# A change to a kernel

A Trainium2 kernel in raw Bass. Each change is traced through the code before it is run; then its result is given, and at the end why.

## The inputs

From the reference program:

~~~python
D_MODEL = 1024
BATCH = 1
SEQ = 512
DEPTH = 1
DEC_BATCH = 8
DEC_SEQ = 1
PAST_LEN = 4096
PAGE_SIZE = 128
D_RNN = D_MODEL
RG_BLOCKS = 8
RG_BW = D_RNN // RG_BLOCKS
CONV_W = 4
RG_C = 8.0
M_HEADS = 4
M_DK = D_MODEL // M_HEADS
M_DV = D_MODEL // M_HEADS
D_M = M_HEADS * M_DV
MLSTM_CHUNK = 128
D_FF = ((8 * D_MODEL // 3) + 255) // 256 * 256
N_MOD = 9
N_IN = D_RNN + 2 * M_HEADS * M_DK + 2 * D_M + 2 * M_HEADS + 2 * D_MODEL
EPS = 1e-6
kernel_name = 'griffin_mlstm_macaron_adaln_step'
~~~

The reference program's inputs, by name, type and shape:

~~~text
x_prompt: float32 [1, 512, 1024]
x_sample: float32 [8, 1, 1024]
state_conv: float32 [1, 8, 3, 1024]
state_rg_h: float32 [1, 8, 1024]
state_C: float32 [1, 8, 4, 256, 256]
state_n: float32 [1, 8, 4, 256]
state_m: float32 [1, 8, 4]
c_prompt: float32 [1, 1024]
c_sample: float32 [8, 1024]
w_ada: float32 [1, 1024, 9216]
b_ada: float32 [1, 9216]
g_norm1: float32 [1, 1024]
w_ff1_in: float32 [1, 1024, 5632]
w_ff1_out: float32 [1, 2816, 1024]
g_norm2: float32 [1, 1024]
w_in: float32 [1, 1024, 7176]
conv_w: float32 [1, 4, 1024]
conv_b: float32 [1, 1024]
w_rg_a: float32 [1, 8, 128, 128]
b_rg_a: float32 [1, 1024]
w_rg_i: float32 [1, 8, 128, 128]
b_rg_i: float32 [1, 1024]
rg_lambda: float32 [1, 1024]
b_ig: float32 [1, 4]
b_fg: float32 [1, 4]
w_br_a: float32 [1, 1024, 1024]
w_br_b: float32 [1, 1024, 1024]
w_out: float32 [1, 1024, 1024]
g_norm3: float32 [1, 1024]
w_ff2_in: float32 [1, 1024, 5632]
w_ff2_out: float32 [1, 2816, 1024]
g_final: float32 [1024]
~~~

## The kernel

This version passes the check below. Parts that the changes do not touch are left out, as marked.

~~~python
from contextlib import ExitStack
import numpy as np
import concourse.bass as bass
from concourse import mybir
from concourse.alu_op_type import AluOpType as ALU
F32 = mybir.dt.float32
F32R = mybir.dt.float32r
ACT = mybir.ActivationFunctionType
P = 128
D = 1024
KT = D // P
NP_ = 512
NB = 8
T = NP_ + NB
HALF = T // 2
D_FF = 2816
FT = D_FF // P
HEADS = 4
DT = 2
HD = DT * P
CH = NP_ // P
CONV_W = 4
NMOD = 9
EPS = 1e-6
QSCALE = HD ** -0.5
NEG = -1e30
# ... lines 27 to 34 stand in the diff
MIX = [("gates", 0)]
for _p, _key in enumerate([("q", 0), ("q", 1), ("k", 0), ("k", 1)]):
# ... lines 37 to 40 left out
EARLY = 4
# ... lines 42 to 50 left out
_at = MIX.index(("gb", 0))
MIX[_at:_at] = [("o", DT * (HEADS - 2)), ("o", DT * (HEADS - 2) + 1)]
for _j in range(KT):
# ... lines 54 to 61 stand in the diff
C_END = C_FFO2 + 3 * KT
T_FFI1 = 0
T_FFO1 = T_FFI1 + 2 * FT
T_MIX = T_FFO1 + KT
T_FFI2 = T_MIX + NMIX
# ... lines 67 to 86 left out
for _h in range(HEADS):
    _groups = head_jobs(_h)
    if _h + 1 < HEADS:
        _places = [MIX.index((w, DT * (_h + 1) + i)) for w in "qkv" for i in range(2)]
    else:
        _places = [MIX.index(("o", DT * _h - 2)), MIX.index(("o", DT * _h - 1))]
        _places += [MIX.index(("gb", j)) for j in range(EARLY)]
# ... lines 94 to 102 stand in the diff
    for _key in AFTER[_i]:
        JOB[_key] = M_MIX + len(JOB)
M_NORM3 = M_MIX + len(JOB)
M_NORM4 = M_NORM3 + 2
S_XN1 = 0
S_HID1 = S_XN1 + 1 + KT
S_XN2 = S_HID1 + FT
S_HA = S_XN2 + 1 + KT
S_HB = S_HA + KT
# ... lines 112 to 117 stand in the diff
          gate_b, st_conv, st_h, st_C, st_n, st_m,
          yT, o_convp, o_convs, o_h, o_Cp, o_Cs, o_ns, o_m):
    ctx = ExitStack()
    with ctx:
        def sb(name, shape, dt=F32, stack=ctx):
            return stack.enter_context(nc.sbuf_tensor(name, shape, dt))
        def sem(name):
            return ctx.enter_context(nc.semaphore(name))
        x = sb("x", [P, KT, T])
        xn_h = sb("xn_h", [P, KT, T], F32R)
        xn_l = sb("xn_l", [P, KT, T], F32R)
# ... lines 129 to 138 stand in the diff
        gb_t = sb("gb_t", [P, 1])
        eps_t = sb("eps_t", [P, 1])
# ... lines 141 to 144 left out
        tb = [sb(f"tb{i}", [P, T]) for i in range(4)]
        ssq = sb("ssq", [P, T])
        rstd = ssq
# ... lines 148 to 164 stand in the diff
        hb_l = sb("hb_l", [P, KT, T], F32R, mix_stack)
        row_i = sb("row_i", [HEADS, T], F32, mix_stack)
        row_f = sb("row_f", [HEADS, T], F32, mix_stack)
        row_m = sb("row_m", [HEADS, T], F32, mix_stack)
        heads_stack = ExitStack()
        q_0 = sb("q_0", [P, DT, T], F32, heads_stack)
        k_0 = sb("k_0", [P, DT, T], F32, heads_stack)
        rg_stack = ExitStack()
        rg_u = [sb(f"rg_u{i}", [P, T], F32, rg_stack) for i in range(2)]
# ... lines 174 to 181 stand in the diff
        mg_h = sb("mg_h", [P, KT, T], F32R, mg_stack)
        mg_l = sb("mg_l", [P, KT, T], F32R, mg_stack)
        mg_stack.close()
# ... lines 185 to 198 left out
        heads_stack.close()
        mix_stack.close()
        n_cs, n_ho = KT * (CONV_W - 1) * NB, KT * (NB + 1)
        convs = ssq[:, 0:n_cs].rearrange("p (k j b) -> p k j b", k=KT, j=CONV_W - 1)
        hout = ssq[:, n_cs:n_cs + n_ho].rearrange("p (k n) -> p k n", k=KT)
# ... lines 204 to 210 stand in the diff
            return ap.rearrange("p (h n) -> p h n", h=2)
        def slot_view(t):
            return big[t % 2][:, :, 0:HALF]
        raw_in = [sem(f"raw_in{i}") for i in range(RING)]
        w_hi_ready = sem("w_hi_ready")
        w_lo_ready = sem("w_lo_ready")
        chunk_done = sem("chunk_done")
        evac = [sem(f"evac{i}") for i in range(2)]
        job_done = sem("job_done")
        taken = [sem(f"taken{i}") for i in range(BANKS)]
# ... lines 221 to 228 stand in the diff
        small_in = sem("small_in")
        cs_ready = sem("cs_ready")
        sq_ready = sem("sq_ready")
        ssq_ready = sem("ssq_ready")
        x_ready = sem("x_ready")
        std_ready = sem("std_ready")
# ... lines 235 to 237 left out
        rg_in = sem("rg_in")
# ... lines 239 to 265 left out
        def wait_evac(eng, t):
            eng.wait_ge(evac[t % 2], t // 2 + 1)
        def wait_taken(eng, m):
# ... lines 269 to 309 stand in the diff
            pool.wait_ge(sel0, 3)
            nc.gpsimd.affine_select(out=ident[:, :], in_=ident[:, :], compare_op=ALU.not_equal, fill=1.0,
                                    base=0, pattern=[[-1, P]], channel_multiplier=1).then_inc(const_ready, 1)
            nc.gpsimd.affine_select(out=maskneg[:, :], in_=maskneg[:, :], compare_op=ALU.is_ge, fill=NEG,
                                    base=0, pattern=[[1, P]], channel_multiplier=-1).then_inc(const_ready, 1)
            nc.gpsimd.affine_select(out=sel[:, :, :], in_=sel[:, :, :], compare_op=ALU.not_equal, fill=1.0,
                                    base=0, pattern=[[-1, HEADS], [0, P]], channel_multiplier=1
# ... lines 317 to 330 stand in the diff
            pool.dma_start(sth[:, :, :], st_h).then_inc(rg_in, 16)
            def load_state(n):
                if n >= 4:
                    pool.wait_ge(c_out[n % 4], 16 * (n // 4))
                pool.dma_start(cst_c[:, n % 4, :, :], st_C[n].rearrange("p (d e) -> p d e", d=DT)
# ... lines 336 to 368 left out
        def _(pe):
            def product(c, c_expr, t, t_half, xh, xl, k0, n, first=True, last=True, ready=None):
                pe.wait_ge(w_lo_ready, c_expr + 1)
                if first and not (isinstance(t_half, int) and t_half == 0):
                    pe.wait_ge(evac[t % 2], t_half)
                out = big[t % 2]
                wh, wl = w_h[c % RING], w_l[c % RING]
                for i in range(n):
                    if ready is not None:
                        pe.wait_ge(lo_ready, ready(k0 + i))
                    w = slice(i * P, (i + 1) * P)
                    for s, (a, b) in enumerate(((wh, xh), (wh, xl), (wl, xh))):
                        for hf in range(2):
                            ins = nc.tensor.matmul(out[:, hf, 0:HALF], a[:, w],
                                                   b[:, k0 + i, hf * HALF:(hf + 1) * HALF],
                                                   start=first and i == 0 and s == 0,
                                                   stop=last and i == n - 1 and s == 2)
                ins.then_inc(chunk_done, 1)
            def job(m):
# ... lines 388 to 429 stand in the diff
                    for jj in range(2):
                        for k, (k0, n) in enumerate(FFO_CHUNKS):
# ... lines 432 to 444 stand in the diff
                m = JOB[key]
                out = job(m)
                h = a
                if kind in ("rga", "rgi"):
                    pe.wait_ge(rg_in, 16 * 7)
                    pe.wait_ge(conv_done, a + 1)
                    ins = nc.tensor.matmul(out[:, 0:HALF], wrg[:, 0 if kind == "rga" else 1, a, :],
                                           rg_u[a % 2][:, b * HALF:(b + 1) * HALF], start=True, stop=True)
                elif kind == "aT":
                    pe.wait_ge(rows_ready, 1)
                    for c in range(CH):
                        ins = nc.tensor.transpose(out[:, c * HEADS:(c + 1) * HEADS],
                                                  row_i[0:HEADS, c * P:(c + 1) * P], ident[0:HEADS, 0:HEADS])
                elif kind == "srow":
                    pe.wait_ge(row_exp, 1)
                    for hh in range(HEADS):
                        ins = nc.tensor.matmul(out[:, hh * 3 * NB:(hh + 1) * 3 * NB], sel[:, hh, :],
                                               rs[:, :, :].rearrange("h a b -> h (a b)"), start=True, stop=True)
                elif kind in ("kT", "vT"):
                    src = k_t[h % 2] if kind == "kT" else v_t
                    wait_evac(pe, T_OF[kind[0], DT * h + b])
                    for c in range(CH):
                        ins = nc.tensor.transpose(out[:, c * P:(c + 1) * P], src[:, b, c * P:(c + 1) * P],
                                                  ident[:, :])
                elif kind == "Bt":
                    ins = nc.tensor.matmul(out[:, 0:NP_], sel[:, h, :], row_f[:, 0:NP_], start=True, stop=True)
                elif kind == "em":
                    ins = nc.tensor.matmul(out[:, 0:NP_], sel[:, h, :], row_m[:, 0:NP_], start=True, stop=True)
                elif kind == "S":
                    for dt in range(DT):
                        ins = nc.tensor.matmul(out[:, b * P:NP_], k_t[h % 2][:, dt, b * P:(b + 1) * P],
                                               q_t[h % 2][:, dt, b * P:NP_], start=dt == 0, stop=dt == DT - 1)
                elif kind in ("den", "num"):
                    for c in range(CH):
# ... lines 479 to 482 left out
                        ins = nc.tensor.matmul(out[:, c * P:NP_], lhs, dmat[:, c, c * P:NP_],
# ... lines 484 to 489 left out
                elif kind == "sm":
# ... lines 491 to 496 left out
                    for bb in range(4):
                        n = h * NB + 4 * b + bb
                        pe.wait_ge(c_in[n % 4], 16 * (n // 4 + 1))
                        for et in range(DT):
                            col = 2 * NB + et * 4 + bb
                            for dt in range(DT):
                                ins = nc.tensor.matmul(out[:, col:col + 1],
# ... lines 504 to 506 left out
                elif kind == "V":
                    pe.wait_ge(prod_ready, 2 * (h + 1))
                    for bb in range(2):
                        for et in range(DT):
                            v_col = sm[:, 2, et, 2 * b + bb:2 * b + bb + 1]
                            ins = nc.tensor.matmul(out[:, bb * HD + et * P:bb * HD + (et + 1) * P],
                                                   v_col.broadcast_to([P, P]), ident[:, :],
                                                   start=True, stop=True)
                ins.then_inc(job_done, 1)
            for i, (what, j) in enumerate(MIX):
                if what == "bra":
                    xh, xl, base = hb_h, hb_l, S_HA
                elif what == "brb":
                    xh, xl, base = hb_h, hb_l, S_HB
                elif what == "out":
                    xh, xl, base = mg_h, mg_l, S_MG
                else:
                    xh, xl, base = xn_h, xn_l, S_XN2 + 1
                t = T_MIX + i
                product(C_MIX + i, C_MIX + i, t, t // 2, xh, xl, 0, KT,
                        ready=(lambda kt: base + kt + 1) if i == 0 or (j == 0 and what in ("bra", "brb", "out"))
                        else None)
# ... lines 529 to 535 stand in the diff
            A = nc.scalar.activation
            own = [0]
            def link(ins):
                own[0] += 1
                ins.then_inc(ach, 1)
                act.wait_ge(ach, own[0])
            def split(c, c_expr, need, width=KT * P):
                act.wait_ge(raw_in[c % RING], need)
                if not isinstance(c_expr, int) or c_expr >= RING:
                    act.wait_ge(chunk_done, c_expr - (RING - 1))
                A(w_h[c % RING][:, 0:width], raw[:, c % RING, 0:width], ACT.Copy).then_inc(w_hi_ready, 1)
            def arrivals(c):
                return 16 * (c // RING + 1)
            def high(s, out, src):
                act.wait_ge(src_ready, sources(s) + 1)
                A(out, src, ACT.Copy).then_inc(hi_ready, 1)
            def squares(n, kt):
                if not isinstance(n, int) or n >= 1:
                    act.wait_ge(ssq_ready, n)
# ... lines 555 to 561 stand in the diff
                root(m)
                high(s_base, xn_h[:, :, NP_:T], ys[:, :, :])
                act.wait_ge(gain_ready, index + 1)
                for kt in range(KT):
                    act.wait_ge(nrm_ready, index * KT + kt + 1)
                    if kt >= 2:
                        act.wait_ge(lo_ready, s_base + kt)
# ... lines 569 to 596 stand in the diff
                            c = co + 3 * jj + k + LEAD
                            if isinstance(i, int) and i * 6 + c >= C_END:
                                continue
                            split(c, i * 6 + c, i * (16 * 6 // RING) + arrivals(c), FFO_CHUNKS[(k + LEAD) % 3][1] * P)
                        act.wait_ge(x_ready, i * 2 + (x_base + jj + 1))
                        squares(i * 2 + (sq_base + jj), i * 2 + jj)
# ... lines 603 to 624 stand in the diff
                for j in pair:
                    p = j % 2
                    for dst, kind, bias in ((rg_r, "rga", V_BA), (rg_i, "rgi", V_BI)):
                        for hf in range(2):
# ... lines 629 to 631 left out
                for j in pair:
# ... lines 633 to 635 left out
                    A(rg_a[p][:, :], rg_r[p][:, :], ACT.Exp, scale=c8[:, 0, j:j + 1]).then_inc(rg_ra, 1)
                    act.wait_ge(rg_ra, 2 * j + 1)
                    A(rg_r[p][:, :], rg_r[p][:, :], ACT.Tanh, scale=c8[:, 1, j:j + 1]).then_inc(rg_ra, 1)
                for j in pair:
                    act.wait_ge(rg_w, j + 1)
                    A(rg_v[j % 2][:, :], rg_v[j % 2][:, :], ACT.Sqrt).then_inc(rg_sq, 1)
            def small_job(key):
                kind, h, b = key
                m = JOB[key]
                src = bank[m % BANKS]
# ... lines 646 to 650 left out
                elif kind == "vT":
                    take(key, vtok[:, :, b * P:(b + 1) * P], src[:, :].rearrange("p (c f) -> p c f", c=CH), ACT.Copy)
                    if b == 1:
# ... lines 654 to 658 left out
                        for c in range(CH):
                            A(dmat[:, c, c * P:(c + 1) * P], tb[3][:, c * P:(c + 1) * P], ACT.Exp).then_inc(d_ready, 1)
                elif kind == "em":
                    if h:
                        act.wait_ge(cp_out, 16 * DT * h)
                    take(key, tb[1][:, 0:NP_], src[:, 0:NP_], ACT.Exp, scale=-1.0)
# ... lines 665 to 671 stand in the diff
                          scale=rsb[:, h, 1, 4 * b + bb:4 * b + bb + 1]).then_inc(c_scaled, 1)
            for i, (what, j) in enumerate(MIX):
                c = C_MIX + i + LEAD
                split(c, c, arrivals(c))
                t = T_MIX + i
                act.wait_ge(chunk_done, C_MIX + i + 1)
                src = slot_view(t)
                e = evac[t % 2]
                if what == "gates":
                    act.wait_ge(rg_in, 16 * 7)
                    A(two(row_i[:, :]), big[t % 2][0:HEADS, :, 0:HALF], ACT.Identity,
                      bias=gb_t[0:HEADS, :]).then_inc(ach, 1)
                    own[0] += 1
                    act.wait_ge(ach, own[0])
                    A(two(row_f[:, :]), big[t % 2][32:32 + HEADS, :, 0:HALF], ACT.Identity,
                      bias=gb_t[32:32 + HEADS, :]).then_inc(e, 1)
# ... lines 688 to 703 left out
                elif what in ("ga", "gb", "o"):
# ... lines 705 to 711 left out
                    A(two(tb[0 if what != "o" else 2][:, :]), src, ACT.Sigmoid).then_inc(e, 1)
# ... lines 713 to 721 left out
                if (what, j) == ("ga", 1):
                    act.wait_ge(f_abs, 1)
                    A(tb[3][0:HEADS, :], tb[3][0:HEADS, :], ACT.Exp, scale=-1.0).then_inc(f_exp, 1)
                elif (what, j) == ("ga", 2):
                    act.wait_ge(row_arg, 1)
                    A(rs[:, :, :], rs[:, :, :], ACT.Exp).then_inc(row_exp, 1)
                for key in AFTER[i]:
# ... lines 729 to 735 stand in the diff
            V = nc.vector
            own = [0]
            def link(ins):
                own[0] += 1
                ins.then_inc(dch, 1)
                dve.wait_ge(dch, own[0])
            def split(c, c_expr, width=KT * P):
                dve.wait_ge(w_hi_ready, c_expr + 1)
                V.tensor_tensor(w_l[c % RING][:, 0:width], raw[:, c % RING, 0:width],
                                w_h[c % RING][:, 0:width], ALU.subtract).then_inc(w_lo_ready, 1)
            def low(s, out, src, hi):
                dve.wait_ge(hi_ready, s + 1)
                V.tensor_tensor(out, src, hi, ALU.subtract).then_inc(lo_ready, 1)
            def add_squares(n, first):
                dve.wait_ge(sq_ready, n + 1)
                if first:
                    V.tensor_copy(ssq[:, :], tb[2][:, :]).then_inc(ssq_ready, 1)
# ... lines 753 to 764 stand in the diff
                        wait_taken(dve, m)
                V.scalar_tensor_tensor(gain[:, :, :], mod[:, scale * KT:(scale + 1) * KT, :], 1.0,
                                       vec[:, g, :].unsqueeze(2).broadcast_to([P, KT, NB + 1]),
                                       ALU.add, ALU.mult).then_inc(gain_ready, 1)
                dve.wait_ge(gain_ready, index + 1)
            def inverse_root(m):
                for hf in range(2):
                    wait_taken(dve, m + hf)
                    s = slice(hf * HALF, (hf + 1) * HALF)
                    link(V.reciprocal(rstd[:, s], rstd[:, s]))
            def norm(index, m, shift, s_base):
# ... lines 776 to 779 left out
                V.tensor_tensor(ys[:, :, :], ys[:, :, :], mod[:, shift * KT:(shift + 1) * KT, 1:],
                                ALU.add).then_inc(src_ready, 1)
# ... lines 782 to 793 left out
            def add_gated(t, kt, gate, ready_count):
                big_t = big[t % 2]
                V.scalar_tensor_tensor(x[:, kt, 0:HALF], big_t[:, 0, 0:HALF], mod[:, gate, 0:1],
                                       x[:, kt, 0:HALF], ALU.mult, ALU.add)
                V.scalar_tensor_tensor(x[:, kt, HALF:NP_], big_t[:, 1, 0:NP_ - HALF], mod[:, gate, 0:1],
                                       x[:, kt, HALF:NP_], ALU.mult, ALU.add)
                V.tensor_tensor(tmp8[:, :], big_t[:, 1, NP_ - HALF:HALF], mod[:, gate, 1:],
# ... lines 801 to 832 stand in the diff
                link(V.memset(ssq[:, :], 0.0))
                def turn(i):
                    for jj in range(2):
                        for k in range(3):
                            c = co + 3 * jj + k + LEAD
                            if isinstance(i, int) and i * 6 + c >= C_END:
                                continue
                            split(c, i * 6 + c, FFO_CHUNKS[(k + LEAD) % 3][1] * P)
                        dve.wait_ge(chunk_done, i * 6 + (co + 3 * jj + 3))
                        add_gated(to + jj, i * 2 + jj, i * 2 + (jj + gate), i + ((to + jj) // 2 + 1))
                        add_squares(i * 2 + (sq_base + jj), False)
                with dve.Fori(0, KT // 2 - 1) as i:
                    turn(i)
                turn(KT // 2 - 1)
            def log1p_times2z(z, z2, p):
                link(V.tensor_tensor(z2, z, z, ALU.mult))
                link(V.tensor_scalar(p, z2, 1.0 / 19, None, ALU.mult))
                for n in range(17, 1, -2):
# ... lines 851 to 866 stand in the diff
            V.scalar_tensor_tensor(sp[:, 0, :], lam, -1.0, lam, ALU.mult, ALU.max).then_inc(sp_abs, 1)
            for p in range(2):
                V.memset(rg_x[p][:, 0:CONV_W - 1], 0.0)
# ... lines 870 to 878 left out
            def conv(j):
# ... lines 880 to 882 left out
                if j == 0:
                    dve.wait_ge(rg_in, 16 * 7)
# ... lines 885 to 942 left out
            def sample_products(h):
# ... lines 944 to 957 left out
                V.tensor_tensor(stn[:, h, :, :], stn[:, h, :, :], kd[:, :, :], ALU.add).then_inc(states_ready, 1)
            def sample_outputs(h):
# ... lines 960 to 967 left out
                for et in range(DT):
# ... lines 969 to 971 left out
                    link(V.tensor_tensor(num, num, sv, ALU.add))
                    link(V.tensor_tensor(hm[:, et, NP_:T], num, den, ALU.mult))
            def small_job(key):
                kind, h, b = key
# ... lines 976 to 982 stand in the diff
                    V.tensor_copy(aT[:, :, :], src[:, 0:CH * HEADS].rearrange("p (c h) -> p c h", c=CH)
                                  ).then_inc(free, 1)
                elif kind == "srow":
                    done()
                    V.tensor_copy(rsb[:, :, :, :], src[:, 0:HEADS * 3 * NB].rearrange("p (h a b) -> p h a b", h=HEADS, a=3)
                                  ).then_inc(free, 1)
                elif kind == "Bt":
# ... lines 990 to 995 left out
                    V.tensor_copy(tb[0][:, 0:NP_], src[:, 0:NP_]).then_inc(free, 1)
# ... lines 997 to 1049 left out
            for i, (what, j) in enumerate(MIX):
# ... lines 1051 to 1062 left out
                elif what == "brb":
# ... lines 1064 to 1069 left out
                    gate = sgb[j] if j < EARLY else tb[0][:, :]
                    V.tensor_tensor(two(tb[1][:, :]), two(gate), slot_view(t), ALU.mult).then_inc(evac[t % 2], 1)
                    wait_evac(dve, t)
                    V.tensor_tensor(tb[1][:, :], tb[1][:, :], ma[:, j, :], ALU.add).then_inc(src_ready, 1)
                    low(S_MG + j, mg_l[:, j, :], tb[1][:, :], mg_h[:, j, :])
                elif what == "o":
                    wait_evac(dve, t)
                    V.tensor_tensor(hm[:, j % DT, :], hm[:, j % DT, :], tb[2][:, :], ALU.mult).then_inc(src_ready, 1)
                    low(S_HB + j, hb_l[:, j, :], hm[:, j % DT, :], hb_h[:, j, :])
                elif what == "out":
                    dve.wait_ge(chunk_done, C_MIX + i + 1)
# ... lines 1081 to 1086 left out
                for jj in RG_AT.get(i, ()):
                    rg_weight(jj)
# ... lines 1089 to 1095 stand in the diff
                    dve.wait_ge(y_out[kt % 2], 16 * (kt // 2))
                V.scalar_tensor_tensor(tb[2 + kt % 2][:, :], x[:, kt, :], vec[:, V_GF, kt:kt + 1], rstd[:, :],
# ... lines 1098 to 1135 left out
    gate_b = np.zeros((P, 1), f32)
    gate_b[0:HEADS, 0] = g["b_ig"][0]
    gate_b[32:32 + HEADS, 0] = g["b_fg"][0]
    vecs = np.stack([g["g_norm1"][0], g["g_norm2"][0], g["g_norm3"][0], g["g_final"], g["conv_b"][0],
                     g["b_rg_a"][0], g["b_rg_i"][0], g["rg_lambda"][0]])
# ... lines 1141 to 1143 left out
        "w_ada": _tiles(g["w_ada"][0]),
        "b_ada": np.ascontiguousarray(g["b_ada"][0].reshape(NMOD * KT, P).T),
        "ff1_in": up(g["w_ff1_in"][0]),
        "ff1_out": _tiles(g["w_ff1_out"][0]),
        "w_mix": w_mix,
        "ff2_in": up(g["w_ff2_in"][0]),
        "ff2_out": _tiles(g["w_ff2_out"][0]),
# ... lines 1151 to 1181 left out
    n_p = np.ascontiguousarray(cp[None, None, :, :, HD])
# ... lines 1183 to 1189 left out
~~~

## The check

Each version is built for the chip and then run in the instruction-level simulator with its race detector on. The run must end, and the outputs must be finite and agree with the reference within bounds. A version can fail by a data race, a semaphore race, a deadlock, NaN or inf, wrong values, a read of memory that it has not written, or a refusal by the build. The simulator fills memory that was never written with NaN and refuses most reads of bytes that still belong to an earlier tile. The race detector takes semaphore waits and drains, with what follows from them, as order. Queue order serves between TensorE's matmuls and transposes, except in the row-tile case below; on another engine it does not order a compute instruction's write after an earlier compute instruction's read, whatever the distance. It also counts as data races, when nothing orders them, two engines on one PSUM bank and 32-partition quadrant, reads included; two matmuls from different row tiles of one tiling mode into one bank and quadrant; and two Pool instructions in which different Q7 cores both read or both write the same 16 partitions, the cores being counted from each operand's start partition. A wait on an engine's compute instruction covers its earlier compute instructions. Most reads of SBUF or PSUM bytes last written under another tensor's name are refused, padding included.

## Change 1, to the kernel above

~~~diff
--- before.py
+++ after.py
@@ -27,8 +27,12 @@
 RING = 3
 LEAD = 2
 BANKS = 4
-ADA_FIRST = 16
-FFI_LOOPS, FFI_BODY = 7, 6
+ADA_FIRST = 2 * KT + 1
+UP1 = "PMPMPMPMM"
+UP2 = "PPPPPP"
+UP1_LOOPS, UP2_LOOPS = 2 * FT // 4, 2 * FT // 6
+SQ_FROM = 6
+MOD_JOBS = (0, 0, 1, 2, 3)
 FFO_CHUNKS = ((0, 8), (8, 8), (16, 6))
 (SH1, SC1, GA1, SH2, SC2, GA2, SH3, SC3, GA3) = range(NMOD)
 (V_G1, V_G2, V_G3, V_GF, V_CB, V_BA, V_BI, V_LAM, NVEC) = range(9)
@@ -54,8 +58,8 @@
     MIX += [("gb", _j)] * (_j >= EARLY) + [("brb", _j)]
 MIX += [("out", _j) for _j in range(KT)]
 NMIX = len(MIX)
-C_FFI1 = 0
-C_FFO1 = C_FFI1 + 2 * FT
+C_FFI1 = ADA_FIRST
+C_FFO1 = C_FFI1 + len(UP1) * UP1_LOOPS
 C_MIX = C_FFO1 + 3 * KT
 C_FFI2 = C_MIX + NMIX
 C_FFO2 = C_FFI2 + 2 * FT
@@ -94,9 +98,9 @@
     for _p, _g in zip(_places, _groups):
         AFTER[_p] += _g
 M_ADA0 = 0
-M_NORM1 = M_ADA0 + ADA_FIRST // 2
+M_NORM1 = M_ADA0 + (ADA_FIRST + 1) // 2
 M_ADA1 = M_NORM1 + 2
-M_NORM2 = M_ADA1 + FFI_LOOPS * 4
+M_NORM2 = M_ADA1 + UP1_LOOPS * BANKS
 M_MIX = M_NORM2 + 2
 JOB = {}
 for _i in range(-1, NMIX):
@@ -112,6 +116,8 @@
 S_MG = S_HB + KT
 S_XN3 = S_MG + KT
 S_HID2 = S_XN3 + 1 + KT
+def computed(m):
+    return m + 1 - (M_NORM1 - M_ADA0) - (M_NORM2 - M_ADA1) * (m >= M_NORM2)
 def sources(s):
     return s - FT * (s >= S_XN2) - FT * (s > S_HID2)
 def build(nc, xT, cT, w_ada, b_ada, ff1_in, ff1_out, w_mix, ff2_in, ff2_out, vecs, conv_w, w_rg,
@@ -129,10 +135,17 @@
         raw = sb("raw", [P, RING, KT * P])
         w_h = [sb(f"w_h{i}", [P, KT * P], F32R) for i in range(RING)]
         w_l = [sb(f"w_l{i}", [P, KT * P], F32R) for i in range(RING)]
-        ada = sb("ada", [P, 2, KT * P])
-        cs = sb("cs", [P, KT, NB + 1])
+        cst_c = sb("cst_c", [P, 4, DT, HD])
+        cs_stack = ExitStack()
+        cs = sb("cs", [P, KT, NB + 1], F32, cs_stack)
+        cs_hl = sb("cs_hl", [P, KT, 2 * (NB + 1)], F32R, cs_stack)
+        badat = sb("badat", [P, NMOD * KT], F32, cs_stack)
+        cs_stack.close()
+        stc = sb("stc", [P, KT, CONV_W - 1, NB])
+        sth = sb("sth", [P, KT, NB])
+        rs = sb("rs", [HEADS, 3, NB])
+        rsb = sb("rsb", [P, HEADS, 3, NB])
         mod = sb("mod", [P, NMOD * KT, NB + 1])
-        badat = sb("badat", [P, NMOD * KT])
         gain = sb("gain", [P, KT, NB + 1])
         vec = sb("vec", [P, NVEC, KT])
         cw = sb("cw", [P, KT, CONV_W])
@@ -148,17 +161,12 @@
         ys = sb("ys", [P, KT, NB])
         tmp8 = sb("tmp8", [P, NB])
         aT = sb("aT", [P, CH, HEADS])
-        rs = sb("rs", [HEADS, 3, NB])
-        rsb = sb("rsb", [P, HEADS, 3, NB])
         stn = sb("stn", [P, HEADS, DT, NB])
         stm = sb("stm", [HEADS, NB])
         hid_stack = ExitStack()
         hid_h = sb("hid_h", [P, FT, T], F32R, hid_stack)
         hid_l = sb("hid_l", [P, FT, T], F32R, hid_stack)
         hid_stack.close()
-        pre_stack = ExitStack()
-        ada_pre = sb("ada_pre", [P, ADA_FIRST, KT * P], F32, pre_stack)
-        pre_stack.close()
         mix_stack = ExitStack()
         ma = sb("ma", [P, KT, T], F32, mix_stack)
         hb_h = sb("hb_h", [P, KT, T], F32R, mix_stack)
@@ -174,8 +182,6 @@
         rg_x = [sb(f"rg_x{i}", [P, CONV_W - 1 + T], F32, rg_stack) for i in range(2)]
         rg_r, rg_i, rg_a, rg_v = ([sb(f"rg_{n}{i}", [P, T], F32, rg_stack) for i in range(2)] for n in "riav")
         wrg = sb("wrg", [P, 2, KT, P], F32, rg_stack)
-        stc = sb("stc", [P, KT, CONV_W - 1, NB], F32, rg_stack)
-        sth = sb("sth", [P, KT, NB], F32, rg_stack)
         c8 = sb("c8", [P, 2, KT], F32, rg_stack)
         rg_stack.close()
         mg_stack = ExitStack()
@@ -204,7 +210,6 @@
         convp = ssq[:, n_cs + n_ho:n_cs + n_ho + KT * (CONV_W - 1)].rearrange("p (k j) -> p k j", k=KT)
         sp = ssq[:, T - 4 * KT:T].rearrange("p (a k) -> p a k", a=4)
         cst = tb[1][:, 0:DT * (HD + 1)].rearrange("p (d e) -> p d e", d=DT)
-        cst_c = ada[:, :, :].rearrange("p a (b d e) -> p (a b) d e", b=2, d=DT)
         big = [ctx.enter_context(nc.psum_tensor(f"big{i}", [P, 2, 512], F32)) for i in range(2)]
         bank = [ctx.enter_context(nc.psum_tensor(f"bank{i}", [P, 512], F32)) for i in range(BANKS)]
         def two(ap):
@@ -221,8 +226,6 @@
         src_ready = sem("src_ready")
         hi_ready = sem("hi_ready")
         lo_ready = sem("lo_ready")
-        pre_in = [sem(f"pre_in{i}") for i in range(4)]
-        ada_in = [sem(f"ada_in{i}") for i in range(2)]
         const_ready = sem("const_ready")
         sel0 = sem("sel0")
         x_in = sem("x_in")
@@ -269,41 +272,39 @@
             eng.wait_ge(taken[m % BANKS], m // BANKS + 1)
         @block.sync
         def _(sp_):
-            sp_.dma_start(x[:, 0:KT // 2, :], xT[:, 0:KT // 2, :]).then_inc(x_in, 16)
-            sp_.dma_start(x[:, KT // 2:, :], xT[:, KT // 2:, :]).then_inc(x_in, 16)
-            for n in range(4):
-                tiles = slice(n * ADA_FIRST // 4, (n + 1) * ADA_FIRST // 4)
-                sp_.dma_start(ada_pre[:, tiles, :], w_ada[tiles].rearrange("t p f -> p t f")).then_inc(pre_in[n], 16)
             def load(c_static, c_expr, src, width=KT * P):
                 if not isinstance(c_expr, int) or c_expr >= RING:
                     sp_.wait_ge(w_lo_ready, c_expr - (RING - 1))
                 sp_.dma_start(raw[:, c_static % RING, 0:width], src).then_inc(raw_in[c_static % RING], 16)
-            def load_ffn(base, w_i, w_o):
-                for k in range(FFI_BODY):
-                    load(base + k, base + k, w_i[k])
-                with sp_.Fori(1, FFI_LOOPS) as i:
-                    for k in range(FFI_BODY):
-                        load(base + k, i * FFI_BODY + (base + k), w_i[i * FFI_BODY + k])
-                for k in range(FFI_LOOPS * FFI_BODY, 2 * FT):
-                    load(base + k, base + k, w_i[k])
-                base += 2 * FT
+            def load_ffn(base, pattern, loops, w_i, w_o):
+                n_p, n_m = pattern.count("P"), pattern.count("M")
+                with sp_.Fori(0, loops) as i:
+                    for k, kind in enumerate(pattern):
+                        before = pattern[:k].count(kind)
+                        src = w_i[i * n_p + before] if kind == "P" else w_ada[i * n_m + (ADA_FIRST + before)]
+                        load(base + k, i * len(pattern) + (base + k), src)
+                base += loops * len(pattern)
+                for n in range(loops * n_p, 2 * FT):
+                    load(base, base, w_i[n])
+                    base += 1
                 with sp_.Fori(0, KT) as i:
                     for k, (k0, n) in enumerate(FFO_CHUNKS):
                         load(base + k, i * 3 + (base + k), w_o[i, :, k0 * P:(k0 + n) * P], n * P)
-            load_ffn(C_FFI1, ff1_in, ff1_out)
+            sp_.dma_start(cs[:, :, :], cT).then_inc(small_in, 16)
+            for c in range(ADA_FIRST):
+                if c == RING:
+                    sp_.dma_start(badat[:, :], b_ada).then_inc(small_in, 16)
+                    sp_.dma_start(vec[:, :, :], vecs).then_inc(small_in, 16)
+                load(c, c, w_ada[c])
+            load_ffn(C_FFI1, UP1, UP1_LOOPS, ff1_in, ff1_out)
             with sp_.Fori(0, NMIX // RING) as i:
                 for k in range(RING):
                     load(C_MIX + k, i * RING + (C_MIX + k), w_mix[i * RING + k])
             for k in range(NMIX // RING * RING, NMIX):
                 load(C_MIX + k, C_MIX + k, w_mix[k])
-            load_ffn(C_FFI2, ff2_in, ff2_out)
+            load_ffn(C_FFI2, UP2, UP2_LOOPS, ff2_in, ff2_out)
         @block.gpsimd
         def _(pool):
-            pool.dma_start(cs[:, :, :], cT).then_inc(small_in, 16)
-            pool.dma_start(badat[:, :], b_ada).then_inc(small_in, 16)
-            pool.dma_start(vec[:, :, :], vecs).then_inc(small_in, 16)
-            for t in range(2):
-                pool.dma_start(ada[:, t, :], w_ada[ADA_FIRST + t]).then_inc(ada_in[t], 16)
             nc.gpsimd.memset(ident[:, :], 0.0).then_inc(sel0, 1)
             nc.gpsimd.memset(maskneg[:, :], 0.0).then_inc(sel0, 1)
             nc.gpsimd.memset(sel[:, :, :], 0.0).then_inc(sel0, 1)
@@ -317,14 +318,6 @@
                                     ).then_inc(const_ready, 1)
             nc.gpsimd.memset(ones[:, :], 1.0).then_inc(const_ready, 1)
             nc.gpsimd.memset(eps_t[:, :], EPS).then_inc(const_ready, 1)
-            with pool.Fori(1, FFI_LOOPS * 4) as q:
-                pool.wait_ge(job_done, q + M_ADA1)
-                for t in range(2):
-                    pool.dma_start(ada[:, t, :], w_ada[q * 2 + (ADA_FIRST + t)]).then_inc(ada_in[t], 16)
-            pool.dma_start(cw[:, :, :], conv_w).then_inc(rg_in, 16)
-            pool.dma_start(gb_t[:, :], gate_b).then_inc(rg_in, 16)
-            pool.dma_start(stn[:, :, :, :], st_n).then_inc(rg_in, 16)
-            pool.dma_start(stm[:, :], st_m).then_inc(rg_in, 16)
             pool.wait_ge(chunk_done, C_MIX)
             pool.dma_start(wrg[:, :, :, :], w_rg).then_inc(rg_in, 16)
             pool.dma_start(stc[:, :, :, :], st_conv).then_inc(rg_in, 16)
@@ -388,42 +381,50 @@
                 if m >= BANKS:
                     pe.wait_ge(taken[m % BANKS], m // BANKS)
                 return bank[m % BANKS]
-            def modulation(out, weights, q16=None):
-                for t in range(2):
-                    if q16 is not None:
-                        pe.wait_ge(ada_in[t], q16)
-                    for kt in range(KT):
-                        ins = nc.tensor.matmul(out[:, t * (NB + 1):(t + 1) * (NB + 1)],
-                                               weights[:, t, kt * P:(kt + 1) * P], cs[:, kt, :],
-                                               start=kt == 0, stop=kt == KT - 1)
-                ins.then_inc(job_done, 1)
+            def modulation(c, c_expr, out):
+                pe.wait_ge(w_lo_ready, c_expr + 1)
+                for kt in range(KT):
+                    for s, w in enumerate((w_h[c % RING], w_l[c % RING])):
+                        ins = nc.tensor.matmul(out, w[:, kt * P:(kt + 1) * P], cs_hl[:, kt, :],
+                                               start=kt == 0 and s == 0, stop=kt == KT - 1 and s == 1)
+                ins.then_inc(chunk_done, 1)
+            def mod_columns(n):
+                return slice(n * 2 * (NB + 1), (n + 1) * 2 * (NB + 1))
             def norm_sums(m, ssq_count):
                 pe.wait_ge(ssq_ready, ssq_count)
                 for hf in range(2):
                     b = job(m + hf)
                     nc.tensor.matmul(b[:, 0:HALF], ones[:, :], ssq[:, hf * HALF:(hf + 1) * HALF],
                                      start=True, stop=True).then_inc(job_done, 1)
-            def ffn(cb, tbase, s_xn, s_hid, with_ada):
+            def ffn(cb, tbase, pattern, loops, s_xn, s_hid):
                 def xn_split(kt):
                     return s_xn + 2 + kt
+                n_p = pattern.count("P")
                 def turn(i):
-                    for k in range(FFI_BODY):
-                        product(cb + k, i * FFI_BODY + (cb + k), tbase + k,
-                                i * (FFI_BODY // 2) + (tbase + k) // 2, xn_h, xn_l, 0, KT,
-                                ready=xn_split if k == 0 else None)
-                        if with_ada and k in (0, 1, 3, 4):
-                            n = (0, 1, 3, 4).index(k)
-                            m = M_ADA1 + n
-                            pe.wait_ge(taken[m % BANKS], i + m // BANKS)
-                            modulation(bank[m % BANKS], ada, i * (4 * 16) + 16 * (n + 1))
-                first = 1 if cb == 0 else 0
+                    n = a = 0
+                    for k, kind in enumerate(pattern):
+                        c = cb + k
+                        if kind == "P":
+                            t = tbase + n
+                            product(c, i * len(pattern) + c, t, i * (n_p // 2) + t // 2, xn_h, xn_l, 0, KT,
+                                    ready=xn_split if k == 0 else None)
+                            n += 1
+                        else:
+                            m = M_ADA1 + MOD_JOBS[a]
+                            first = MOD_JOBS.index(MOD_JOBS[a])
+                            if a == first:
+                                pe.wait_ge(taken[m % BANKS], i + m // BANKS)
+                            modulation(c, i * len(pattern) + c, bank[m % BANKS][:, mod_columns(a - first)])
+                            a += 1
+                first = 1 if tbase == 0 else 0
                 if first:
                     turn(0)
-                with pe.Fori(first, FFI_LOOPS) as i:
+                with pe.Fori(first, loops) as i:
                     turn(i)
-                for k in range(FFI_LOOPS * FFI_BODY, 2 * FT):
-                    product(cb + k, cb + k, tbase + k, (tbase + k) // 2, xn_h, xn_l, 0, KT)
-                cb += 2 * FT
+                cb += loops * len(pattern)
+                for n in range(loops * n_p, 2 * FT):
+                    product(cb, cb, tbase + n, (tbase + n) // 2, xn_h, xn_l, 0, KT)
+                    cb += 1
                 tbase += 2 * FT
                 pe.wait_ge(lo_ready, s_hid + FT - 1)
                 with pe.Fori(0, KT // 2) as i:
@@ -432,13 +433,12 @@
                             product(cb + 3 * jj + k, i * 6 + (cb + 3 * jj + k), tbase + jj,
                                     i + (tbase + jj) // 2, hid_h, hid_l, k0, n, first=k == 0, last=k == 2,
                                     ready=(lambda kt: s_hid + FT) if k == 2 and jj == 0 else None)
+            pe.wait_ge(cs_ready, 3)
+            for c in range(ADA_FIRST):
+                modulation(c, c, job(M_ADA0 + c // 2)[:, mod_columns(c % 2)])
             pe.wait_ge(const_ready, 5)
-            pe.wait_ge(cs_ready, 1)
-            for q in range(ADA_FIRST // 2):
-                pe.wait_ge(pre_in[q // 2], 16)
-                modulation(job(M_ADA0 + q), ada_pre[:, 2 * q:2 * q + 2, :])
             norm_sums(M_NORM1, KT)
-            ffn(C_FFI1, T_FFI1, S_XN1, S_HID1, True)
+            ffn(C_FFI1, T_FFI1, UP1, UP1_LOOPS, S_XN1, S_HID1)
             norm_sums(M_NORM2, 2 * KT)
             def small_job(key):
                 kind, a, b = key
@@ -529,7 +529,7 @@
                 for key in AFTER[i]:
                     small_job(key)
             norm_sums(M_NORM3, 3 * KT)
-            ffn(C_FFI2, T_FFI2, S_XN3, S_HID2, False)
+            ffn(C_FFI2, T_FFI2, UP2, UP2_LOOPS, S_XN3, S_HID2)
             norm_sums(M_NORM4, 4 * KT)
         @block.scalar
         def _(act):
@@ -555,7 +555,7 @@
                 A(tb[2][:, :], x[:, kt, :], ACT.Square).then_inc(sq_ready, 1)
             def root(m):
                 for hf in range(2):
-                    act.wait_ge(job_done, m + hf + 1)
+                    act.wait_ge(job_done, computed(m + hf))
                     A(rstd[:, hf * HALF:(hf + 1) * HALF], bank[(m + hf) % BANKS][:, 0:HALF], ACT.Sqrt,
                       bias=eps_t[:, :], scale=1.0 / D).then_inc(taken[(m + hf) % BANKS], 1)
             def norm(index, m, shift, s_base):
@@ -569,28 +569,26 @@
                     A(tb[2 + kt % 2][:, 0:NP_], tb[kt % 2][:, 0:NP_], ACT.Identity,
                       bias=mod[:, shift * KT + kt, 0:1], scale=gain[:, kt, 0:1]).then_inc(src_ready, 1)
                     high(s_base + 1 + kt, xn_h[:, kt, 0:NP_], tb[2 + kt % 2][:, 0:NP_])
-            def ffn(cb, tbase, s_hid, sq_base, x_base):
-                def step(k, i, peeled):
-                    off = 0 if peeled else i * FFI_BODY
-                    third = 0 if peeled else i * (FFI_BODY // 2)
-                    c = cb + k + LEAD
-                    split(c, off + c, arrivals(c) + (0 if peeled else i * (16 * FFI_BODY // RING)))
-                    t = tbase + k
-                    if k % 2 == 0:
-                        act.wait_ge(chunk_done, off + (cb + k + 1))
+            def ffn(cb, tbase, pattern, loops, s_hid, sq_base, x_base):
+                n_p = pattern.count("P")
+                def step(c, t, i, kind):
+                    after = i * len(pattern)
+                    split(c + LEAD, after + (c + LEAD),
+                          i * (16 * len(pattern) // RING) + arrivals(c + LEAD))
+                    if kind == "P" and t % 2 == tbase % 2:
+                        act.wait_ge(chunk_done, after + (c + 1))
                         A(two(tb[0][:, :]), slot_view(t), ACT.Silu).then_inc(evac[t % 2], 1)
-                    else:
-                        act.wait_ge(evac[t % 2], third + (t // 2 + 1))
-                        A(hid_h[:, third + k // 2, :], tb[1][:, :], ACT.Copy).then_inc(hi_ready, 1)
-                first = 1 if cb == 0 else 0
-                for k in range(FFI_BODY * first):
-                    step(k, 0, True)
-                with act.Fori(first, FFI_LOOPS) as i:
-                    for k in range(FFI_BODY):
-                        step(k, i, False)
-                for k in range(FFI_LOOPS * FFI_BODY, 2 * FT):
-                    step(k, 0, True)
-                co = cb + 2 * FT
+                    elif kind == "P":
+                        act.wait_ge(evac[t % 2], i * (n_p // 2) + (t // 2 + 1))
+                        A(hid_h[:, i * (n_p // 2) + (t - tbase) // 2, :], tb[1][:, :], ACT.Copy).then_inc(hi_ready, 1)
+                with act.Fori(0, loops) as i:
+                    for k, kind in enumerate(pattern):
+                        step(cb + k, tbase + pattern[:k].count("P"), i, kind)
+                cb += loops * len(pattern)
+                for n in range(loops * n_p, 2 * FT):
+                    step(cb, tbase + n, 0, "P")
+                    cb += 1
+                co = cb
                 def turn(i):
                     for jj in range(2):
                         for k in range(3):
@@ -603,22 +601,28 @@
                 with act.Fori(0, KT // 2 - 1) as i:
                     turn(i)
                 turn(KT // 2 - 1)
-            act.wait_ge(small_in, 16 * 3)
+            for n in range(2):
+                tiles = slice(n * KT // 2, (n + 1) * KT // 2)
+                act.dma_start(x[:, tiles, :], xT[:, tiles, :]).then_inc(x_in, 16)
+            act.wait_ge(small_in, 16)
             A(cs[:, :, :], cs[:, :, :], ACT.Silu).then_inc(cs_ready, 1)
-            act.wait_ge(x_in, 32)
-            for kt in range(KT):
-                squares(kt, kt)
-            for c in range(LEAD):
+            act.wait_ge(cs_ready, 1)
+            A(cs_hl[:, :, 0:NB + 1], cs[:, :, :], ACT.Copy).then_inc(cs_ready, 1)
+            for c in range(ADA_FIRST + LEAD):
                 split(c, c, arrivals(c))
+                if c >= SQ_FROM and c < SQ_FROM + KT:
+                    if c == SQ_FROM:
+                        act.wait_ge(x_in, 32)
+                    squares(c - SQ_FROM, c - SQ_FROM)
             act.wait_ge(const_ready, 5)
             norm(0, M_NORM1, SH1, S_XN1)
-            ffn(C_FFI1, T_FFI1, S_HID1, KT, 0)
+            ffn(C_FFI1, T_FFI1, UP1, UP1_LOOPS, S_HID1, KT, 0)
             norm(1, M_NORM2, SH2, S_XN2)
             act.wait_ge(sp_abs, 1)
             A(sp[:, 1, :], sp[:, 0, :], ACT.Exp, scale=-1.0).then_inc(exp_sp, 1)
             def take(key, out, in_, func, **kw):
                 m = JOB[key]
-                act.wait_ge(job_done, m + 1)
+                act.wait_ge(job_done, computed(m))
                 return A(out, in_, func, **kw).then_inc(taken[m % BANKS], 1)
             def rg_gates(pair):
                 act.wait_ge(lo_ready, S_HA + pair[0])
@@ -665,7 +669,7 @@
                 elif kind == "C":
                     take(key, cst[:, b, :], src[:, 0:HD + 1], ACT.Copy)
                 elif kind == "sm":
-                    act.wait_ge(job_done, m + 1)
+                    act.wait_ge(job_done, computed(m))
                     for bb in range(4):
                         n = h * NB + 4 * b + bb
                         A(cst_c[:, n % 4, :, :], cst_c[:, n % 4, :, :], ACT.Identity,
@@ -729,7 +733,7 @@
                     small_job(key)
             norm(2, M_NORM3, SH3, S_XN3)
             act.wait_ge(state_out, 16 * 5)
-            ffn(C_FFI2, T_FFI2, S_HID2, 3 * KT, 2 * KT)
+            ffn(C_FFI2, T_FFI2, UP2, UP2_LOOPS, S_HID2, 3 * KT, 2 * KT)
             root(M_NORM4)
         @block.vector
         def _(dve):
@@ -753,12 +757,13 @@
                 else:
                     dve.wait_ge(ssq_ready, n)
                     V.tensor_tensor(ssq[:, :], ssq[:, :], tb[2][:, :], ALU.add).then_inc(ssq_ready, 1)
-            def mod_tiles(m_static, m_expr, tile):
-                dve.wait_ge(job_done, m_expr + 1)
-                V.tensor_tensor(mod[:, bass.ds(tile, 2), :],
-                                bank[m_static % BANKS][:, 0:2 * (NB + 1)].rearrange("p (t n) -> p t n", t=2),
-                                badat[:, bass.ds(tile, 2)].unsqueeze(2).broadcast_to([P, 2, NB + 1]),
-                                ALU.add).then_inc(taken[m_static % BANKS], 1)
+            def mod_tiles(m, c_done, tile, n):
+                dve.wait_ge(chunk_done, c_done)
+                out = mod[:, bass.ds(tile, n), :]
+                src = bank[m % BANKS][:, 0:n * 2 * (NB + 1)].rearrange("p (t a n) -> p t a n", t=n, a=2)
+                link(V.tensor_tensor(out, src[:, :, 0, :],
+                                     badat[:, bass.ds(tile, n)].unsqueeze(2).broadcast_to([P, n, NB + 1]), ALU.add))
+                V.tensor_tensor(out, out, src[:, :, 1, :], ALU.add).then_inc(taken[m % BANKS], 1)
             def set_gain(index, scale, g, last_job):
                 if last_job is not None:
                     for m in range(last_job - BANKS, last_job):
@@ -801,32 +806,33 @@
                                 ALU.mult).then_inc(evac[t % 2], 1)
                 dve.wait_ge(evac[t % 2], ready_count)
                 V.tensor_tensor(x[:, kt, NP_:T], x[:, kt, NP_:T], tmp8[:, :], ALU.add).then_inc(x_ready, 1)
-            def ffn(cb, tbase, s_hid, gate, sq_base, with_ada):
-                def step(k, i, peeled):
-                    off = 0 if peeled else i * FFI_BODY
-                    third = 0 if peeled else i * (FFI_BODY // 2)
-                    c = cb + k + LEAD
-                    split(c, off + c)
-                    if k % 2:
-                        j = k // 2
-                        t = tbase + k
-                        dve.wait_ge(chunk_done, off + (cb + k + 1))
+            def ffn(cb, tbase, pattern, loops, s_hid, gate, sq_base):
+                n_p = pattern.count("P")
+                def step(c, t, i, kind, a):
+                    after, third = i * len(pattern), i * (n_p // 2)
+                    split(c + LEAD, after + (c + LEAD))
+                    if kind == "P" and t % 2 != tbase % 2:
+                        j = (t - tbase) // 2
+                        dve.wait_ge(chunk_done, after + (c + 1))
                         dve.wait_ge(evac[(t - 1) % 2], third + ((t - 1) // 2 + 1))
                         dve.wait_ge(lo_ready, third + (s_hid + j))
                         V.tensor_tensor(two(tb[1][:, :]), two(tb[0][:, :]), slot_view(t),
                                         ALU.mult).then_inc(evac[t % 2], 1)
                         low(third + (s_hid + j), hid_l[:, third + j, :], tb[1][:, :], hid_h[:, third + j, :])
-                    if with_ada and not peeled and k in (0, 1, 3, 4):
-                        n = (0, 1, 3, 4).index(k)
-                        mod_tiles(M_ADA1 + n, i * 4 + (M_ADA1 + n), i * 8 + (ADA_FIRST + 2 * n))
-                with dve.Fori(0, FFI_LOOPS) as i:
-                    for k in range(FFI_BODY):
-                        step(k, i, False)
-                for k in range(FFI_LOOPS * FFI_BODY, 2 * FT):
-                    step(k, 0, True)
-                co = cb + 2 * FT
+                    elif kind == "M" and MOD_JOBS[a] not in MOD_JOBS[a + 1:]:
+                        first = MOD_JOBS.index(MOD_JOBS[a])
+                        m = M_ADA1 + MOD_JOBS[a]
+                        mod_tiles(m, after + (c + 1), i * len(MOD_JOBS) + (ADA_FIRST + first), a + 1 - first)
+                with dve.Fori(0, loops) as i:
+                    for k, kind in enumerate(pattern):
+                        step(cb + k, tbase + pattern[:k].count("P"), i, kind, pattern[:k].count("M"))
+                cb += loops * len(pattern)
+                for n in range(loops * n_p, 2 * FT):
+                    step(cb, tbase + n, 0, "P", 0)
+                    cb += 1
+                co = cb
                 to = tbase + 2 * FT
-                if with_ada:
+                if tbase == T_FFI1:
                     for m in range(M_NORM2 - BANKS, M_NORM2):
                         wait_taken(dve, m)
                 link(V.tensor_scalar(mod[:, gate:gate + KT, :], mod[:, gate:gate + KT, :], 0.5, None, ALU.mult))
@@ -851,16 +857,22 @@
                     link(V.scalar_tensor_tensor(p, p, 1.0 / n, z2, ALU.add, ALU.mult))
                 link(V.scalar_tensor_tensor(p, p, 1.0, z, ALU.add, ALU.mult))
                 link(V.tensor_scalar(p, p, 2.0, None, ALU.mult))
-            for kt in range(KT):
-                add_squares(kt, kt == 0)
-            dve.wait_ge(small_in, 16 * 3)
-            for q in range(ADA_FIRST // 2):
-                mod_tiles(M_ADA0 + q, M_ADA0 + q, 2 * q)
-            for c in range(LEAD):
+            dve.wait_ge(cs_ready, 2)
+            V.tensor_tensor(cs_hl[:, :, NB + 1:], cs[:, :, :], cs_hl[:, :, 0:NB + 1],
+                            ALU.subtract).then_inc(cs_ready, 1)
+            for c in range(ADA_FIRST + LEAD):
                 split(c, c)
+                if c >= SQ_FROM and c < SQ_FROM + KT:
+                    add_squares(c - SQ_FROM, c == SQ_FROM)
+                done = c - LEAD + 1
+                if done > 0 and (done % 2 == 0 or done == ADA_FIRST):
+                    first = (done - 1) // 2 * 2
+                    if first == 0:
+                        dve.wait_ge(small_in, 16 * 3)
+                    mod_tiles(M_ADA0 + first // 2, done, first, done - first)
             set_gain(0, SC1, V_G1, M_NORM1)
             norm(0, M_NORM1, SH1, S_XN1)
-            ffn(C_FFI1, T_FFI1, S_HID1, GA1 * KT, KT, True)
+            ffn(C_FFI1, T_FFI1, UP1, UP1_LOOPS, S_HID1, GA1 * KT, KT)
             set_gain(1, SC2, V_G2, None)
             norm(1, M_NORM2, SH2, S_XN2)
             lam = vec[:, V_LAM, :]
@@ -976,7 +988,7 @@
                 m = JOB[key]
                 src = bank[m % BANKS]
                 def done():
-                    dve.wait_ge(job_done, m + 1)
+                    dve.wait_ge(job_done, computed(m))
                 free = taken[m % BANKS]
                 if kind == "aT":
                     done()
@@ -1089,7 +1101,7 @@
             set_gain(2, SC3, V_G3, None)
             norm(2, M_NORM3, SH3, S_XN3)
             dve.wait_ge(state_out, 16 * 5)
-            ffn(C_FFI2, T_FFI2, S_HID2, GA3 * KT, 3 * KT, False)
+            ffn(C_FFI2, T_FFI2, UP2, UP2_LOOPS, S_HID2, GA3 * KT, 3 * KT)
             inverse_root(M_NORM4)
             for kt in range(KT):
                 if kt >= 2:
~~~

### Trace

1. Hunks in order.
- Constants: `ADA_FIRST` 17, patterns `UP1`/`UP2`, loops 11 and 7, `MOD_JOBS`.
- Chunk bases: `C_FFI1` 17, `C_FFO1` 17+99 = 116.
- Job bases: `M_NORM1` 9, `M_ADA1` 11, `M_NORM2` 55, `M_MIX` 57; `computed(m)` is new.
- Buffers: `ada` and `ada_pre` go; `cst_c` is its own tensor; `cs`, `cs_hl`, `badat` share bytes with `stc`, `sth`, `rs`, `rsb`.
- Semaphores `pre_in` and `ada_in` go.
- Sync: loads `cs`, `badat`, `vec` on `small_in` and streams `w_ada` through `raw`.
- Pool: loses the small loads, the `ada` loop and four `rg_in` loads.
- PE: `modulation` uses the ring, `cs_hl` and `chunk_done`; `ffn` follows a pattern.
- ACT: `computed` waits, x loads, the `cs_hl` high part, earlier splits.
- DVE: `mod_tiles` adds two halves; the `cs_hl` low part is new.

2. Modulation counts. 17 tiles come first, then 11 trips × 5 M chunks = 55, total 72 = 9·8. The sync index `w_ada[i * n_m + (ADA_FIRST + before)]` ends at 10·5+17+4 = 71. Trip length 9 is divisible by `RING`, so static slots stay right. The arrivals step is 16·9/3 = 48 per trip, also right.

3. PSUM jobs. Are the `taken` counts right with nine early jobs? Jobs 0..8 and norm jobs 9, 10 occupy banks 0..3. For m=11 (bank 3) PE waits `i + 2`; at trip 0 jobs 3 and 7 make 2. For m=12 (bank 0) it waits 3, from jobs 0, 4, 8. For m=13 it waits 3 (1, 5, 9) and for m=14 3 (2, 6, 10). In trip 5 bank 3 needs 7, and in trip 10 it needs 12; each trip adds one per bank. Norm job 55 on bank 3 needs 13 = 2+11. `link(...)` completes the first addition before the second reads `mod`. The counts close.

4. `job_done`. It now rises only in norm sums and small jobs. `computed(9)` = 9+1−9 = 1, `computed(10)` = 2, `computed(55)` = 55+1−9−44 = 3 and `computed(57)` = 5. These match the PE increments.

5. Products. `n_p` = 4, so 11·4 = 44 = 2·FT and the remainder loop is empty. With `UP2` it is 7·6 = 42 plus two peeled chunks. For t=2 in trip 0, evac[0] must be 1; for trip 5, t=2, it must be 5·2+1 = 11. The first trip is peeled on PE for the zero test, and `first` now keys on `tbase == 0`, which keeps that peel with `C_FFI1` = 17.

6. Shared bytes of `cs_stack`. Might `stc` or `sth` overwrite `badat` early? Pool writes them after `pool.wait_ge(chunk_done, C_MIX)`. The FFO1 products from the third on need `w_lo_ready` of later chunks, which DVE issues after its last `mod_tiles`, and a wait covers earlier instructions of that engine. `cs_hl` reads on PE precede that count too. Closed.

7. `cs_hl` contents. ACT writes columns 0..8 with cs_ready 2, DVE writes 9..17 with cs_ready 3, and PE waits for 3. The output has 18 columns; `mod_columns(n)` gives two groups, 36 columns, inside one bank. The second group's `start` clears only bits in the bank, and the first group is already finished, so its data survives, as the Trainium skill says of `first_mm`.

8. `small_in`. ACT now runs `act.wait_ge(small_in, 16)` and at once reads `cs`. Sync issues `cs`, then load(0), load(1), load(2), none of which waits, because `c_expr >= RING` is false for them. At c=3 the test `if c == RING` holds, and both `sp_.dma_start(badat...)` and `sp_.dma_start(vec...)` stand before `load(c, c, w_ada[c])`. The only wait that could hold them back, `sp_.wait_ge(w_lo_ready, 1)`, is inside load(3), after them. So three DMAs, 48 increments in all, are in flight on one semaphore.

9. Does queue order rescue the wait at 16? The Trainium skill's DMA page says completion is not FIFO per issuing engine, and that two DMAs in flight on one semaphore can pass a wait before the first has landed. A mixture of the increments of `cs` and of the later loads can meet the wait while `cs` is unfinished. No other ACT wait stands before the read of `cs`. This is a wait that different increments can meet, at the start of the kernel. The later DVE wait of 48 is sound but does not cover ACT's read.

10. `x_in`: two x loads on ACT, each 16, awaited only at 32. That one is sound.

11. Loads removed on Pool. The old sequence on `rg_in` was `cw`, `gb_t`, `stn`, `stm`, `wrg`, `stc`, `sth`: seven. The diff removes the first four and no added line loads them. Three remain, 48 in all. The waits `act.wait_ge(rg_in, 16 * 7)` at "gates", the PE one and `dve.wait_ge(rg_in, 16 * 7)` in `conv` ask for 112. Left-out lines are unchanged, and the earlier seven visible loads made exactly 112.

12. So ACT would stop at MIX index 0: it cannot pass "gates", the `evac` increment never comes, and PE stalls on later products. That is a certain hang, but it comes after the whole first feed-forward, long after the `small_in` wait.

13. Operand legality: `src[:, :, 0, :]` is one PSUM input per DVE instruction beside SBUF inputs, with fp32 output in SBUF. Nothing is refused here. The freed `ada_pre` only shrinks space, and `cst_c` replaces `ada` at the same 8 KiB.

14. Weighing. There are two faults. The missing `rg_in` loads leave a wait for 112 against 48, a hang on every schedule if the run gets that far. The partial wait on `small_in` has three unordered increments that can meet it, holds by the code's structure whatever the timing, and is met in the first microseconds. With the race detector on, the forecast is that the semaphore race is reported first; the hang is the main alternative.

Verdict before the run: it fails with a semaphore race (chance of passing: 2 in 100).

### Result

The version failed with a semaphore race.

~~~text
SemaphoreRace: SP (I-56) increments semaphore 119:small_in from 16 to 32 and is not ordered after Activation (I-7406)'s wait for it >= 16, which can be met by SP (I-52) (incremented it to 16) and also by this update: on hardware the wait may pass after either.
~~~

## Trying a fix

Steps 8 and 9 found it: I-7406 is ACT's `small_in` wait for 16, I-52 the `cs` load, and I-56, taking 16 to 32, the `badat` load. Ordering both later loads after `cs` lands keeps the total at 48. Step 11's four missing `rg_in` loads are restored too.

~~~diff
--- before.py
+++ after.py
@@ -294,4 +294,5 @@
             for c in range(ADA_FIRST):
                 if c == RING:
+                    sp_.wait_ge(small_in, 16)
                     sp_.dma_start(badat[:, :], b_ada).then_inc(small_in, 16)
                     sp_.dma_start(vec[:, :, :], vecs).then_inc(small_in, 16)
@@ -319,4 +320,8 @@
             nc.gpsimd.memset(ones[:, :], 1.0).then_inc(const_ready, 1)
             nc.gpsimd.memset(eps_t[:, :], EPS).then_inc(const_ready, 1)
+            pool.dma_start(cw[:, :, :], conv_w).then_inc(rg_in, 16)
+            pool.dma_start(gb_t[:, :], gate_b).then_inc(rg_in, 16)
+            pool.dma_start(stn[:, :, :, :], st_n).then_inc(rg_in, 16)
+            pool.dma_start(stm[:, :], st_m).then_inc(rg_in, 16)
             pool.wait_ge(chunk_done, C_MIX)
             pool.dma_start(wrg[:, :, :, :], w_rg).then_inc(rg_in, 16)
~~~

Both later `small_in` increments now follow the one that ACT's wait counts, while DVE still waits for all 48. Sync waits only on the `cs` load already issued, so no cycle forms. The four restored loads bring `rg_in` to 112; their destinations are tensors outside the shared stacks, so they may start early. The main risk is a further fault in left-out lines or in the bytes shared by `badat` and `stc`, which the early stop hid. Chance of passing: 85 in 100.

The patched version failed with a data race.

~~~text
RaceCondition: Single-core race (core 0)
READ(mod) without proper synchronization with prior op WRITE(mod) which is DVE instruction #97, but this READ is only synchronized with DVE instructions through #94.
Prior Instruction I-8953 : DVE TensorTensor out=[dt.float32@mod_set:R[DVE_tmp_8966][[648, 128], [1, 18]]] in=[dt.float32@bank3_set:[[512, 128], [18, 2], [1, 9]], dt.float32@badat_set:R[DVE_tmp_8960][[72, 128], [1, 2], [0, 9]]] op=AluOpType.add  update:S[dch]++1
Current Instruction I-8969 : DVE TensorTensor wait:S[dch]>=14 out=[dt.float32@mod_set:R[DVE_tmp_8966][[648, 128], [1, 18]]] in=[dt.float32@mod_set:R[DVE_tmp_8966][[648, 128], [1, 18]], dt.float32@bank3_set+9:[[512, 128], [18, 2], [1, 9]]] op=AluOpType.add  update:S[taken3]++1
~~~

### A second try, on top of the first

The first fault is gone; another that it hid now shows. I-8953 is the first addition of `mod_tiles` on `bank3`, so job 11 with two tiles; I-8969 is the second, reading the same 18 columns of `mod`. Change 1 ordered them with `link`, whose `own[0]` is a Python count taken once when the loop body is traced. Each trip makes four links, so `dch` rises by 4 per trip while the wait stays at 14. Trip 0 is covered; from trip 1 the wait is already met, and write #97 stays beyond #94. Links after the loop are 40 counts stale as well. The repair tried here gives a count that moves with `i`. A semaphore used only by `mod_tiles` does that: 9 early jobs, then `i * BANKS` plus the job's place, and `own` again counts only straight-line links.

~~~diff
--- before.py
+++ after.py
@@ -231,4 +231,5 @@
         x_in = sem("x_in")
         small_in = sem("small_in")
+        mod_half = sem("mod_half")
         cs_ready = sem("cs_ready")
         sq_ready = sem("sq_ready")
@@ -763,10 +764,12 @@
                     dve.wait_ge(ssq_ready, n)
                     V.tensor_tensor(ssq[:, :], ssq[:, :], tb[2][:, :], ALU.add).then_inc(ssq_ready, 1)
-            def mod_tiles(m, c_done, tile, n):
+            def mod_tiles(m, c_done, tile, n, count):
                 dve.wait_ge(chunk_done, c_done)
                 out = mod[:, bass.ds(tile, n), :]
                 src = bank[m % BANKS][:, 0:n * 2 * (NB + 1)].rearrange("p (t a n) -> p t a n", t=n, a=2)
-                link(V.tensor_tensor(out, src[:, :, 0, :],
-                                     badat[:, bass.ds(tile, n)].unsqueeze(2).broadcast_to([P, n, NB + 1]), ALU.add))
+                V.tensor_tensor(out, src[:, :, 0, :],
+                                badat[:, bass.ds(tile, n)].unsqueeze(2).broadcast_to([P, n, NB + 1]),
+                                ALU.add).then_inc(mod_half, 1)
+                dve.wait_ge(mod_half, count)
                 V.tensor_tensor(out, out, src[:, :, 1, :], ALU.add).then_inc(taken[m % BANKS], 1)
             def set_gain(index, scale, g, last_job):
@@ -828,5 +831,6 @@
                         first = MOD_JOBS.index(MOD_JOBS[a])
                         m = M_ADA1 + MOD_JOBS[a]
-                        mod_tiles(m, after + (c + 1), i * len(MOD_JOBS) + (ADA_FIRST + first), a + 1 - first)
+                        mod_tiles(m, after + (c + 1), i * len(MOD_JOBS) + (ADA_FIRST + first), a + 1 - first,
+                                  i * BANKS + (M_NORM1 - M_ADA0 + MOD_JOBS[a] + 1))
                 with dve.Fori(0, loops) as i:
                     for k, kind in enumerate(pattern):
@@ -875,5 +879,5 @@
                     if first == 0:
                         dve.wait_ge(small_in, 16 * 3)
-                    mod_tiles(M_ADA0 + first // 2, done, first, done - first)
+                    mod_tiles(M_ADA0 + first // 2, done, first, done - first, first // 2 + 1)
             set_gain(0, SC1, V_G1, M_NORM1)
             norm(0, M_NORM1, SH1, S_XN1)
~~~

The early calls wait for 1 to 9, and trip `i` waits for 4i+10 to 4i+13, ending at 53 after 44 loop jobs, so each wait covers exactly the addition just issued. Without `link` in the loop, later `dch` waits match their increments. One semaphore is added where six went. The remaining risk is a fault past the first up-projection, such as the reuse of the `cs_stack` bytes or a left-out count; steps 4 to 6 make that less likely. Chance of passing: 86 in 100.

The patched version passed the check.

The pass confirms the three repairs together: the `small_in` order, the four restored `rg_in` loads and the `mod_half` counts. No run tested the `rg_in` loads alone, and the patched version was not run on a chip. The first try named bytes shared by `badat` and `stc`, but by the declared order and sizes `badat` starts 864 bytes into the shared region and `stc` ends at 768, so `badat` shares bytes with `sth`, `rs` and `rsb` instead. The patch cures the faults. It gives up the overlap of the `cs` load with those of `badat` and `vec`, which a separate semaphore for `cs` would keep.

## Why change 1 failed

The deciding rule is the one that step 9 takes from the DMA page: a wait for part of what a shared semaphore receives can pass before its load has landed, if another increment is ordered neither after the wait nor after the increments that the wait counts. Before the change ACT waited for `16 * 3`, the whole total. A chip could be harmed too: ACT could apply Silu to a partly landed `cs`.

The second fault's rule: where a runtime loop keeps raising a semaphore that is not reset, a wait in the loop for that trip's increment must have a value that moves with the trip, and a Python counter does not give one, because a Python counter advances only while code is generated.

The trace in hindsight. The forecast was right. Steps 8 and 9 decided it: three DMAs issued before any wait, and a wait for 16 out of 48.

Step 3 is false in "`link(...)` completes the first addition before the second reads `mod`", as the first try's run showed. That holds in the first trip of the 11-trip `Fori` and not from the second on. The Trainium skill's VectorE page says that DRAIN does not supply this order either.

Step 14's "two faults" is therefore three. The first run settles the `small_in` doubt only. The `rg_in` hang was never run: the patched version passes with the four loads restored, which fits step 11's count.

To carry over. When a change makes a wait on a shared DMA semaphore ask for less than its total, check that every increment which the wait does not count is ordered after the wait, or after the increments that it does count. When a helper with a generation-time counter moves into a runtime loop, recount its wait value on the second trip.
